# A change to a kernel

A Trainium2 kernel in raw Bass. Each change is traced through the code before it is run; then its result is given, and at the end why.

## The inputs

From the reference program:

~~~python
D_MODEL = 1024
BATCH = 1
SEQ = 256
DEPTH = 2
PLE_DIM = 256
D_FF = 2816
SB_HEADS = 8
SB_HEAD_DIM = 64
DF_HEADS = 4
DF_QK_DIM = 64
DF_V_DIM = 2 * DF_QK_DIM
SB_W = SB_HEADS * SB_HEAD_DIM
DF_QK_W = DF_HEADS * 2 * DF_QK_DIM
DF_W = DF_HEADS * DF_V_DIM
IN_SPLITS = (SB_W, SB_W, SB_W, DF_QK_W, DF_QK_W, DF_W, D_MODEL, D_MODEL)
D_IN = SB_W * 3 + DF_QK_W * 2 + DF_W + 2 * D_MODEL
BLOCK_Q = 128
ROPE_THETA = 10000.0
NORM_EPS = 1e-6
SUBLN_EPS = 1e-5
kernel_name = "hybrid_stickbreak_diffattn_macaron_trunk"
_drawn_inputs = setup_inputs
def setup_inputs(seed: int = 0) -> dict:
    key = jax.random.key(seed)
    ks = jax.random.split(key, 24)
    f32 = jnp.float32
    def w(k, shape, fan_in):
        return jax.random.normal(k, shape, f32) * (fan_in ** -0.5)
    def gain(k, n):
        return 1.0 + 0.05 * jax.random.normal(k, (DEPTH, n), f32)
    offsets = jax.random.randint(ks[2], (BATCH, 1), 0, SEQ, dtype=jnp.int32)
    positions = (jnp.arange(SEQ, dtype=jnp.int32)[None, :] + offsets).astype(jnp.int32)
    return {
        "x": jax.random.normal(ks[0], (BATCH, SEQ, D_MODEL), f32),
        "p": jax.random.normal(ks[1], (DEPTH, BATCH, SEQ, PLE_DIM), f32),
        "positions": positions,
        "ffn1_pre_g": gain(ks[3], D_MODEL),
        "ffn1_w_gu": w(ks[4], (DEPTH, D_MODEL, 2 * D_FF), D_MODEL),
        "ffn1_w_down": w(ks[5], (DEPTH, D_FF, D_MODEL), D_FF),
        "ffn1_post_g": gain(ks[6], D_MODEL),
        "mix_pre_g": gain(ks[7], D_MODEL),
        "w_in": w(ks[8], (DEPTH, D_MODEL, D_IN), D_MODEL),
        "diff_lambda": 0.1 * jax.random.normal(ks[9], (DEPTH, 4, DF_QK_DIM), f32),
        "diff_subln_g": gain(ks[10], DF_V_DIM),
        "w_branch_sb": w(ks[11], (DEPTH, SB_W, D_MODEL), SB_W),
        "w_branch_diff": w(ks[12], (DEPTH, DF_W, D_MODEL), DF_W),
        "w_out": w(ks[13], (DEPTH, D_MODEL, D_MODEL), D_MODEL),
        "mix_post_g": gain(ks[14], D_MODEL),
        "ffn2_pre_g": gain(ks[15], D_MODEL),
        "ffn2_w_gu": w(ks[16], (DEPTH, D_MODEL, 2 * D_FF), D_MODEL),
        "ffn2_w_down": w(ks[17], (DEPTH, D_FF, D_MODEL), D_FF),
        "ffn2_post_g": gain(ks[18], D_MODEL),
        "ple_pre_g": gain(ks[19], D_MODEL),
        "w_ple_gate": w(ks[20], (DEPTH, D_MODEL, D_MODEL), D_MODEL),
        "w_ple_proj": w(ks[21], (DEPTH, PLE_DIM, D_MODEL), PLE_DIM),
        "ple_post_g": gain(ks[22], D_MODEL),
    }
def setup_inputs(seed=0):
    import zlib
    import numpy as np
    out = dict(_drawn_inputs(seed))
    spreads = {}
    factors = {'ffn2_post_g': 3.184, 'ple_pre_g': 4.167}
    for name, (base, spread) in spreads.items():
        noise = np.random.default_rng([zlib.crc32(name.encode()), seed]).standard_normal(out[name].shape)
        drawn = base * np.exp(spread * noise) if base else spread * noise
        out[name] = __import__('jax').numpy.asarray(drawn.astype(out[name].dtype))
    for name, factor in factors.items():
        out[name] = (out[name] * factor).astype(out[name].dtype)
    return out
~~~

## The kernel

This version passes the check below. Parts that the changes do not touch are left out, as marked.

~~~python
import math
from contextlib import ExitStack
import numpy as np
import concourse.bass as bass
from concourse import mybir
ALU = mybir.AluOpType
ACT = mybir.ActivationFunctionType
AX_X = mybir.AxisListType.X
F32 = mybir.dt.float32
F32R = mybir.dt.float32r
BF16 = mybir.dt.bfloat16
I32 = mybir.dt.int32
P = 128
DEPTH, SEQ, D = 2, 256, 1024
PLE, FF = 256, 2816
SB_HEADS, SB_D = 8, 64
DF_HEADS, DF_D = 4, 64
DF_V = 2 * DF_D
THETA, EPS, SUB_EPS = 10000.0, 1e-6, 1e-5
NEG = -1.0e30
TT = SEQ // P
KD = D // P
FC = 256
NC = FF // FC
W = 512
SLOTS = 3
UNIT = 2048
U_FFN = 3 * NC
U_FFN1 = 0
U_WIN = U_FFN1 + U_FFN
U_BSB = U_WIN + 20
U_BDF = U_BSB + 2
U_WOUT = U_BDF + 2
U_FFN2 = U_WOUT + 4
U_PROJ = U_FFN2 + U_FFN
U_GATE = U_PROJ + 1
UNITS = U_GATE + 4
assert UNITS % SLOTS == 0
SBQ, SBK, SBV, DFQ, DFK, DFV = range(6)
SB_Z0, SB_C0, SB_P0 = 6, 7, 8
DF_Z0, DF_T0, DF_P0 = 12, 13, 14
BY_ACT = (0, 1, 3, 4, 6, 7, 8, 9)
QK_ORDER = {SBQ: 0, SBK: 1, DFQ: 2, DFK: 3}
WARM_UP = 30
MEANS = 20
HTS = NC + 1
FACTOR = (0.5, 1.0, 0.5, 1.0)
LAM_INIT = [0.8 - 0.6 * math.exp(-0.3 * n) for n in range(DEPTH)]
ROUND = 1.5 * 2.0 ** 23
TWO_PI = [6.28125, round((2 * math.pi - 6.28125) * 2 ** 21) / 2 ** 21]
TWO_PI.append(2 * math.pi - sum(TWO_PI))
PI_IN = 3.1415925
def trunk_kernel(nc, a, out):
    with ExitStack() as ctx:
        def sb(name, shape, dt=F32):
            return ctx.enter_context(nc.sbuf_tensor(name, shape, dt))
        def sem(name):
            return ctx.enter_context(nc.semaphore(name))
        ps = ctx.enter_context(nc.psum_tensor("ps", [P, 8, W], F32))
        def bank(b):
            return ps[:, b, :]
        def pair(b):
            return ps[:, b:b + 2, :].rearrange("p b n -> p (b n)")
        raw = sb("raw", [P, SLOTS, UNIT])
        w_hi = sb("w_hi", [P, SLOTS, UNIT], F32R)
        w_lo = sb("w_lo", [P, SLOTS, UNIT], F32R)
# ... lines 67 to 78 left out
        g_cols = sb("g_cols", [P, 4, (DEPTH + 1) * KD])
        g_sub = sb("g_sub", [P, DEPTH + 1])
        g_layer = sb("g_layer", [P, 33])
# ... lines 82 to 85 left out
        neg_inits = sb("neg_inits", [P, DEPTH + 1])
        neg_init = sb("neg_init", [P, 1])
# ... lines 88 to 124 left out
        ident = sb("ident", [P, P])
# ... lines 126 to 130 left out
        pos_i = sb("pos_i", [P, TT], I32)
        pos_f = sb("pos_f", [P, TT])
        freq = sb("freq", [P, 32])
        rope_c = sb("rope_c", [P, TT, 64])
        rope_s = sb("rope_s", [P, TT, 64])
# ... lines 136 to 140 left out
        g_rows = mixed_t[:, P:2 * P]
        ang, turns, cos_in = (mixed[:, 64 * n:64 * n + 64].rearrange("p (t f) -> p t f", t=TT) for n in range(3))
        raw_in = [sem(f"raw_in{s}") for s in range(SLOTS)]
        hi_ready = sem("hi_ready")
        split_done = sem("split_done")
        units_used = sem("units_used")
# ... lines 147 to 210 left out
        ple_sig = sem("ple_sig")
        ple_e = sem("ple_e")
        layer_g = sem("layer_g")
        post_in = [sem(f"post_in{s}") for s in range(2)]
        p_in = sem("p_in")
        g_in = sem("g_in")
        last_g_in = sem("last_g_in")
        lam_loaded = sem("lam_loaded")
        pos_in = sem("pos_in")
        const_id = sem("const_id")
        const_all = sem("const_all")
        cols_turned = sem("cols_turned")
        cols_kept = sem("cols_kept")
        d_lam = sem("d_lam")
        setup_step = sem("setup_step")
        angles = sem("angles")
        sines = sem("sines")
        rope_ready = sem("rope_ready")
# ... lines 229 to 233 left out
        X_BANK = ((0, 1, 2, 3), (6, 7, 0, 1), (4, 5, 2, 3), (2, 3, 0, 1), (0, 1, 2, 3))
        HT_BANK, P_BANK = 6, 7
        GU_BANK = (4, 5)
        WIN_BANK = ((4, 5), (2, 3))
        DOWN_PAIR = (0, 2)
        OUT_PAIR = (0, 6)
        Y_SB_PAIR = (4, 2)
        Y_DF_PAIR = (0, 6)
        E_PAIR = (4, 6)
        GATE_PAIR = (0, 2)
        QK_PAIR, OS_PAIR, OD_PAIR = 6, 0, 6
        SB_BANK = (0, 1)
        DF_BANK = (6, 7)
        SB_OUT = 384
        def slot(u):
            return u % SLOTS
        def wait_product(eng, done, count, i, u, t, c=0):
            if t == 0:
                eng.wait_ge(done, count)
            else:
                eng.wait_ge(units_used, UNITS * i + 3 * c + u + 1 + SLOTS)
        F_UNIT = (U_WIN - 1, U_FFN2 - 1, U_PROJ - 1, UNITS - 1)
        block = ctx.enter_context(nc.Block())
        @block.sync
        def _(sp_):
            for n, name in ((0, "ffn1_pre_g"), (1, "mix_pre_g")):
                sp_.dma_start(g_rows[2 * KD * n:2 * KD * (n + 1), :],
                              a[name].rearrange("l (k p) -> (l k) p", p=P)).then_inc(g_in, 16)
            def load(i, u, parts, c=0):
                sp_.wait_ge(split_done, UNITS * i + 3 * c + u + 1)
                for dst, src in parts:
                    sp_.dma_start(dst, src).then_inc(raw_in[slot(u)], 16)
            def load_gu(i, u, w, step, s, c=0):
                dst = raw[:, slot(u), :].rearrange("p (k g n) -> p k g n", k=4, g=2)
                rows = w[bass.ds(i, 1), s * 4 * P:(s + 1) * 4 * P, :].rearrange("o (k p) n -> p (o k) n", p=P)
                load(i, u, [(dst[:, :, g, :], rows[:, :, bass.ds(step * FC + g * FF, FC)]) for g in range(2)], c)
            def load_deep(i, u, w, row, c=0):
                dst = raw[:, slot(u), :].rearrange("p (k n) -> p k n", k=2)
                load(i, u, [(dst[:, k, :], w[bass.ds(i, 1), bass.ds(row + k * P, P), :].rearrange("o p n -> p (o n)"))
                            for k in range(2)], c)
            def load_ffn(i, u0, w_gu, w_down):
                for s in range(2):
                    load_gu(i, u0 + s, w_gu, 0, s)
                with sp_.Fori(1, NC) as c:
                    load_gu(i, u0 - 1, w_gu, c, 0, c)
                    load_gu(i, u0, w_gu, c, 1, c)
                    load_deep(i, u0 + 1, w_down, c * FC - FC, c)
                load_deep(i, u0 + U_FFN - 1, w_down, (NC - 1) * FC)
            with sp_.Fori(0, DEPTH) as i:
                load_ffn(i, U_FFN1, a["ffn1_w_gu"], a["ffn1_w_down"])
                for m in range(20):
                    dst = raw[:, slot(U_WIN + m), :].rearrange("p (k n) -> p k n", k=4)
# ... lines 286 to 291 left out
                    load_deep(i, U_BDF + s, a["w_branch_diff"], 2 * P * s)
                for s in range(4):
                    load_deep(i, U_WOUT + s, a["w_out"], 2 * P * s)
                load_ffn(i, U_FFN2, a["ffn2_w_gu"], a["ffn2_w_down"])
                load_deep(i, U_PROJ, a["w_ple_proj"], 0)
                for s in range(4):
                    load_deep(i, U_GATE + s, a["w_ple_gate"], 2 * P * s)
            for t in range(TT):
                for n in range(2):
                    sp_.wait_ge(h_ready, 16 * DEPTH + 2 * t + n + 1)
                    sp_.dma_start(out[0, t * P:(t + 1) * P, n * W:(n + 1) * W],
                                  h[:, t, n * W:(n + 1) * W]).then_inc(out_done, 16)
            sp_.wait_ge(out_done, 16 * 2 * TT)
        @block.gpsimd
        def _(pool):
            pool.memset(ident[:, :], 0.0).then_inc(blank, 1)
            pool.dma_start(g_rows[48:64, :], a["ple_pre_g"].rearrange("l (k p) -> (l k) p", p=P)
                           ).then_inc(last_g_in, 16)
            pool.dma_start(g_rows[64:66, :], a["diff_subln_g"]).then_inc(last_g_in, 16)
            pool.wait_ge(blank, 1)
            pool.affine_select(out=ident[:, :], in_=ident[:, :], compare_op=ALU.not_equal, fill=1.0,
                               base=0, pattern=[[-1, P]], channel_multiplier=1).then_inc(const_id, 1)
            for t in range(TT):
                pool.dma_start(pos_i[:, t:t + 1], a["positions"][0, t * P:(t + 1) * P].rearrange(
                    "(p o) -> p o", o=1)).then_inc(pos_in, 16)
            pool.memset(neg_half[:, :], -0.5)
            pool.memset(eps_norm[:, :], EPS)
# ... lines 319 to 335 left out
                                          compare_op=ALU.is_ge, fill=NEG, base=0, pattern=[[-1, P]],
                                          channel_multiplier=1)
            last.then_inc(const_all, 1)
            def rsqrt_mean(i, order, mean, ms, r, eps):
                pool.tensor_tensor(ms, mean, eps[:, 0:ms.shape[1]], ALU.add).then_inc(mean_done, 1)
                pool.wait_ge(mean_done, MEANS * i + order + 1)
                return pool.tensor_tensor(r, ms, neg_half[:, 0:ms.shape[1]], ALU.pow)
            def pre_norm(i, n, order):
                for t in range(TT):
                    pool.wait_ge(squared_pre, 8 * i + 2 * n + t + 1)
                    rsqrt_mean(i, order + t, mean_pre[:, t:t + 1], ms_pre[:, t:t + 1], r_pre[:, t:t + 1],
                               eps_norm).then_inc(pre_scale, 1)
            def post_norm(i, n, order):
                for t in range(TT):
                    pool.wait_ge(squared_post, 8 * i + 2 * n + t + 1)
                    rsqrt_mean(i, order + t, mean_post[:, t:t + 1], ms_post[:, t:t + 1], r_post[:, t:t + 1],
                               eps_half if FACTOR[n] == 0.5 else eps_norm).then_inc(post_scale, 1)
            def rope(i, k):
                for t in range(TT):
# ... lines 355 to 365 left out
                                       ).then_inc(rope_parts, 1)
                    pool.wait_ge(rope_parts, 4 * i + 2 * k + t + 1)
                    pool.tensor_tensor(slab[:, t, :], slab_c[:, t, :], rope_b[:, t, :], ALU.add).then_inc(roped, 1)
            with pool.Fori(0, DEPTH) as i:
                pre_norm(i, 0, 0)
                post_norm(i, 0, 2)
                pre_norm(i, 1, 4)
                pool.wait_ge(pre_scale, 8 * i + 4)
                pool.tensor_tensor(r_query[:, :], r_pre[:, :], q_factor[:, :], ALU.mult).then_inc(query_scale, 1)
                pool.wait_ge(rope_ready, 1)
                rope(i, 0)
                rope(i, 1)
                for hd in range(DF_HEADS):
# ... lines 379 to 385 left out
                post_norm(i, 3, 18)
        @block.scalar
        def _(act):
            act.dma_start(g_rows[32:48, :], a["ffn2_pre_g"].rearrange("l (k p) -> (l k) p", p=P)).then_inc(g_in, 16)
            def load_x(idx):
                rows, cols = slice(idx // 2 * P, (idx // 2 + 1) * P), slice(idx % 2 * W, (idx % 2 + 1) * W)
                act.dma_start(h[:, idx // 2, cols], a["x"][0, rows, cols]).then_inc(h_loaded[idx], 16)
            load_x(0)
            act.preload_act_table_set("silu_and_others")
            load_x(1)
            def high(i, u, gain=None, ks=4, c=0, halves=(0, 1)):
                s = slot(u)
                for half in halves:
                    if half == 0:
                        act.wait_ge(raw_in[s], 32 * (UNITS // 3) * i + 32 * c + 32 * (u // 3) + 32)
                        act.wait_ge(units_used, UNITS * i + 3 * c + u + 1)
                    pieces = 2 if ks == 4 and gain is not None else 1
                    n = UNIT // 2 // pieces
                    for k in range(pieces * half, pieces * half + pieces):
                        part = slice(k * n, (k + 1) * n)
                        if gain is None:
                            last = act.activation(w_hi[:, s, part], raw[:, s, part], ACT.Copy)
                        else:
                            g = gain + (k if ks > 1 else 0)
                            last = act.activation(w_hi[:, s, part], raw[:, s, part], ACT.Copy,
                                                  scale=g_layer[:, g:g + 1])
                    last.then_inc(hi_ready, 1)
            def high_inputs(i, q, t, halves=(0, 1)):
                for n in halves:
                    idx = 2 * t + n
                    act.wait_ge(x_turned, 20 * i + 4 * q + idx + 1)
                    act.activation(x_hi[:, 4 * n:4 * n + 4, t * P:(t + 1) * P],
                                   bank(X_BANK[q][idx]).rearrange("p (k n) -> p k n", k=4),
                                   ACT.Copy).then_inc(x_high, 1)
            def square_pre(i, n, t):
                act.wait_ge(h_ready, 16 * i + 4 * n + 2 * t + 2)
                act.activation(tmp[:, t, :], h[:, t, :], ACT.Square, scale=D ** -0.5,
                               accum_out=mean_pre[:, t:t + 1]).then_inc(squared_pre, 1)
# ... lines 424 to 447 left out
            def high_ht(i, f, c):
                act.wait_ge(ht_turned, 2 * HTS * i + HTS * f + c + 1)
                act.activation(ht_hi[:, :, :], bank(HT_BANK).rearrange("p (k n) -> p k n", k=2),
                               ACT.Copy).then_inc(ht_high, 1)
# ... lines 452 to 456 left out
            def silu(i, f, step, u, t, c=0):
                wait_product(act, gu_done, 2 * NC * i + NC * f + step + 1, i, u, t, c)
                act.activation(glu[:, t, 0, :], bank(GU_BANK[t])[:, 0:FC], ACT.Silu,
                               scale=r_pre[:, t:t + 1]).then_inc(silu_done, 1)
            def ffn(i, f, u0, g0, next_unit, loads):
# ... lines 462 to 464 left out
                act.wait_ge(pre_scale, 8 * i + 4 * f + 2)
                silu(i, f, 0, u0 + 1, 1)
                high(i, u0 + 3, g0 + 4, halves=(1,))
                loads()
                with act.Fori(1, NC - 1) as c:
                    high(i, u0 + 1, c=c)
                    high_ht(i, f, c - 1)
                    high(i, u0 + 2, g0, c=c)
                    for t in range(TT):
                        silu(i, f, c, u0, t, c)
                    high(i, u0 + 3, g0 + 4, c=c)
                high(i, u0 + 3 * NC - 2)
                high_ht(i, f, NC - 2)
                high(i, u0 + 3 * NC - 1)
                for t in range(TT):
# ... lines 480 to 584 left out
            def load_post(i, name, n, s):
                act.wait_ge(h_ready, 16 * i + 4 * n + 4)
                act.dma_start(post_g[:, s, :],
                              a[name][bass.ds(i, 1), :].rearrange("o n -> (o n)").partition_broadcast(P)
                              ).then_inc(post_in[s], 16)
            act.wait_ge(layer_g, 1)
            high_inputs(0, 0, 0, (0,))
            load_x(2)
            load_x(3)
            high(0, 0, 0)
            high_inputs(0, 0, 0, (1,))
            high(0, 1, 4)
            square_pre(0, 0, 0)
            high(0, 2, 0)
            act.wait_ge(angles, 1)
            act.activation(rope_s[:, :, 32:64], ang[:, :, :], ACT.Sin)
            act.activation(rope_c[:, :, 0:32], cos_in[:, :, :], ACT.Sin).then_inc(sines, 1)
            high_inputs(0, 0, 1)
            square_pre(0, 0, 1)
            with act.Fori(0, DEPTH) as i:
                def loads():
                    load_post(i, "ffn1_post_g", 0, 0)
                    load_post(i, "mix_post_g", 0, 1)
                    act.dma_start(lam_layer[:, :, :].rearrange("p f d -> p (f d)"),
                                  a["diff_lambda"][bass.ds(i, 1), :, :].rearrange("o f d -> (o f d)"
                                                                                  ).partition_broadcast(P)
                                  ).then_inc(lam_loaded, 16)
                    act.dma_start(p_nat[:, :, :], a["p"][bass.ds(i, 1), 0, :, :].rearrange(
                        "o (t p) n -> p (o t) n", p=P)).then_inc(p_in, 16)
# ... lines 614 to 655 left out
        def _(dve):
            dve.memset(freq[:, 0:1], 1.0).then_inc(split_done, SLOTS)
            dve.memset(freq[:, 1:2], float(np.float32(THETA ** (-1 / 32)))).then_inc(h_ready, 4)
            for j in range(2, 32):
                last = dve.memset(freq[:, j:j + 1], float(np.float32(THETA ** (-j / 32))))
            linked = [0]
            def link(ins):
                linked[0] += 1
                ins.then_inc(setup_step, 1)
                dve.wait_ge(setup_step, linked[0])
            link(last)
            dve.wait_ge(cols_turned, 1)
            dve.tensor_copy(g_cols[:, :, 0:DEPTH * KD], bank(0)[:, 0:64].rearrange("p (n k) -> p n k", n=4))
            for n in range(DEPTH):
                dve.memset(neg_inits[:, n:n + 1], -LAM_INIT[n])
                last = dve.tensor_scalar(g_sub[:, n:n + 1], bank(0)[:, 64 + n:65 + n], 1.0 - LAM_INIT[n],
                                         None, ALU.mult)
            last.then_inc(cols_kept, 1)
            dve.wait_ge(cols_kept, 1)
            def start_layer(i):
                dve.tensor_copy(neg_init[:, :], neg_inits[:, bass.ds(i, 1)])
                dve.tensor_copy(g_layer[:, 32:33], g_sub[:, bass.ds(i, 1)])
                dve.tensor_copy(g_layer[:, 0:32].rearrange("p (n k) -> p n k", n=4),
                                g_cols[:, :, bass.ds(i * KD, KD)]).then_inc(layer_g, 1)
            start_layer(0)
            def low(i, u, gain=None, ks=4, c=0, halves=(0, 1)):
                s = slot(u)
                whi = w_hi[:, s, :].bitcast(F32)
                for half in halves:
                    dve.wait_ge(hi_ready, 2 * UNITS * i + 6 * c + 2 * u + half + 1)
                    pieces = 2 if ks == 4 and gain is not None else 1
                    n = UNIT // 2 // pieces
# ... lines 688 to 693 left out
                            last = dve.scalar_tensor_tensor(out=w_lo[:, s, part], in0=raw[:, s, part],
                                                            scalar=g_layer[:, g:g + 1], in1=whi[:, part],
                                                            op0=ALU.mult, op1=ALU.subtract)
                    if half:
                        last.then_inc(split_done, 1)
            def low_inputs(i, q, t, halves=(0, 1)):
                for n in halves:
                    idx = 2 * t + n
                    dve.wait_ge(x_high, 20 * i + 4 * q + idx + 1)
                    part = (slice(None), slice(4 * n, 4 * n + 4), slice(t * P, (t + 1) * P))
                    dve.tensor_tensor(x_lo[part], bank(X_BANK[q][idx]).rearrange("p (k n) -> p k n", k=4),
                                      x_hi[part].bitcast(F32), ALU.subtract).then_inc(x_split, 1)
# ... lines 706 to 739 left out
            HALVES = [slice(0, W), slice(W, D)]
# ... lines 741 to 899 left out
                low(i, U_WIN + 27)
                low(i, U_FFN2, 16)
            low_inputs(0, 0, 0, (0,))
            low(0, 0, 0)
            low_inputs(0, 0, 0, (1,))
            low(0, 1, 4)
            dve.wait_ge(pos_in, 16 * TT)
            link(dve.tensor_copy(pos_f[:, :], pos_i[:, :]))
            for t in range(TT):
                last = dve.tensor_scalar(ang[:, t, :], freq[:, :], pos_f[:, t:t + 1], None, ALU.mult)
            link(last)
            link(dve.tensor_scalar(turns[:, :, :], ang[:, :, :], 1 / (2 * math.pi), ROUND, ALU.mult, ALU.add))
            link(dve.tensor_scalar(turns[:, :, :], turns[:, :, :], -ROUND, None, ALU.add))
            for part in TWO_PI:
                link(dve.scalar_tensor_tensor(out=ang[:, :, :], in0=turns[:, :, :], scalar=-part, in1=ang[:, :, :],
                                              op0=ALU.mult, op1=ALU.add))
            link(dve.tensor_scalar(ang[:, :, :], ang[:, :, :], PI_IN, -PI_IN, ALU.min, ALU.max))
            link(dve.scalar_tensor_tensor(out=cos_in[:, :, :], in0=ang[:, :, :], scalar=-1.0, in1=ang[:, :, :],
                                          op0=ALU.mult, op1=ALU.min))
            dve.tensor_scalar(cos_in[:, :, :], cos_in[:, :, :], math.pi / 2, None, ALU.add).then_inc(angles, 1)
            dve.wait_ge(sines, 1)
            dve.tensor_scalar(rope_s[:, :, 0:32], rope_s[:, :, 32:64], -1.0, None, ALU.mult)
            dve.tensor_copy(rope_c[:, :, 32:64], rope_c[:, :, 0:32]).then_inc(rope_ready, 1)
            low_inputs(0, 0, 1, (0,))
            low(0, 2, 0)
            low_inputs(0, 0, 1, (1,))
            with dve.Fori(0, DEPTH) as i:
                ffn(i, 0, U_FFN1, 0, lambda: low(i, U_WIN, 8))
                boundary(i, 0, 1, DOWN_PAIR, lambda n: low(i, U_WIN + 1, 12, halves=(n,)),
# ... lines 929 to 951 left out
                with dve.If(i < DEPTH - 1):
                    dve.wait_ge(split_done, UNITS * (i + 1) + SLOTS)
                    start_layer(i + 1)
                    dve.wait_ge(layer_g, i + 2)
                    low(i + 1, 0, 0)
                embed(0)
                embedded(0)
                with dve.If(i < DEPTH - 1):
                    low(i + 1, 1, 4, halves=(0,))
                    low_inputs(i + 1, 0, 0)
                embed(1)
                with dve.If(i < DEPTH - 1):
                    low(i + 1, 1, 4, halves=(1,))
                embedded(1)
                with dve.If(i < DEPTH - 1):
                    low_inputs(i + 1, 0, 1, (0,))
                    low(i + 1, 2, 0)
                    low_inputs(i + 1, 0, 1, (1,))
        @block.tensor
        def _(pe):
            pe.wait_ge(const_id, 1)
            pe.wait_ge(g_in, 16 * 3)
            pe.wait_ge(last_g_in, 16 * 2)
            pe.transpose(bank(0)[:, 0:66], g_rows[0:66, :], ident[0:66, 0:66]).then_inc(cols_turned, 1)
            pe.transpose(bank(1)[:, 0:66], g_rows[0:66, :], ident[0:66, 0:66]).then_inc(units_used, SLOTS)
            def exact(dst, x_h, x_l, w_h, w_l, first, last):
                pe.matmul(dst, x_h, w_h, start=first, stop=False)
                pe.matmul(dst, x_h, w_l, start=False, stop=False)
                return pe.matmul(dst, x_l, w_h, start=False, stop=last)
# ... lines 981 to 998 left out
            def begin(i, u, c=0):
                pe.wait_ge(split_done, UNITS * i + 3 * c + u + 1 + SLOTS)
            def turn(i, q, idx):
                t, n = idx // 2, idx % 2
                if q == 2:
                    pe.wait_ge(merged, 4 * i + idx + 1)
                    src = gates[:, 0, t, :]
                else:
                    pe.wait_ge(h_ready, 16 * i + 4 * (q - (q > 2)) + idx + 1)
                    src = h[:, t, :]
                if q == 0:
                    pe.wait_ge(h_loaded[idx], 16)
                for k in range(4):
                    mm = pe.transpose(bank(X_BANK[q][idx])[:, k * P:(k + 1) * P],
                                      src[:, (4 * n + k) * P:(4 * n + k + 1) * P], ident[:, :])
                mm.then_inc(x_turned, 1)
            def turned_at(i, q, idxs, at):
                return {k: (lambda idx=idx: turn(i, q, idx)) for idx, k in zip(idxs, at)}
            def inputs(i, q, t, n):
                pe.wait_ge(x_split, 20 * i + 4 * q + 2 * t + n + 1)
            def by_tiles(i, u, product, done=None, before=None):
                for t in range(TT):
                    for s in range(2):
                        if t == 0:
                            begin(i, u + s)
                        mm = product(s, t, (before or {}).get((s, t)))
                        if t == 1:
                            mm.then_inc(units_used, 1)
                        elif s == 1 and done is not None:
                            mm.then_inc(done, 1)
# ... lines 1029 to 1043 left out
            def ffn(i, f, q, u0, before_last):
# ... lines 1045 to 1059 left out
                def step(c, at, first=False):
                    gate_up(u0 - 1, 0, c, at)
                    turn_ht(i, f, c - 1)
                    gate_up(u0, 1, c, at)
                    down(u0 + 1, c - 1, first=first, c=at)
                def first_gate_up(s, t, before):
                    inputs(i, q, t, s)
                    return wide(slot(u0 + s), bank(GU_BANK[t]), x_hi, x_lo, 4 * s, t, s == 0, s == 1, before)
                def last_down(s, t, before):
                    if s == 0:
                        pe.wait_ge(ht_split, 2 * HTS * i + HTS * f + NC - 1)
                    else:
                        pe.wait_ge(ht_split, 2 * HTS * i + HTS * f + NC + t)
                    xh, xl = (x_hi, x_lo) if s else (ht_hi, ht_lo)
                    return deep(slot(u0 + 3 * NC - 2 + s), DOWN_PAIR[t], xh, xl, 0, t, False, s == 1, before)
                by_tiles(i, u0, first_gate_up, gu_done, {(1, 0): turned_at(i, q, (2,), (3 if q == 0 else 2,)),
                                                         (0, 1): turned_at(i, q, (3,), (1,))})
                step(1, 1, first=True)
                with pe.Fori(2, NC - 1) as c:
                    step(c, c)
# ... lines 1080 to 1237 left out
            NEXT_INPUT = {0: 1, 3: 4}
# ... lines 1239 to 1242 left out
                        mm = pe.transpose(bank(P_BANK)[:, k * SEQ + t * P:k * SEQ + (t + 1) * P],
                                          p_nat[:, t, k * P:(k + 1) * P], ident[:, :])
                mm.then_inc(p_turned, 1)
            pe.wait_ge(cols_kept, 1)
            for idx in range(2):
                turn(0, 0, idx)
            for n in range(WARM_UP):
                pe.transpose(bank(7)[:, 0:P], ident[:, :], ident[:, :])
            with pe.Fori(0, DEPTH) as i:
                ffn(i, 0, 0, U_FFN1, lambda: None)
                pe.wait_ge(const_all, 1)
# ... lines 1254 to 1273 left out
_NAMES = ["x", "p", "positions",
# ... lines 1275 to 1278 left out
def kernel(**inputs):
# ... lines 1280 to 1283 left out
    for name in _NAMES:
        x = np.ascontiguousarray(inputs[name])
        arrays[f"in_{name}"] = x
        args[name] = nc.dram_tensor(f"in_{name}", x.shape, mybir.dt.from_np(x.dtype), kind="ExternalInput").ap()
    out = nc.dram_tensor("out_h", (1, SEQ, D), F32, kind="ExternalOutput").ap()
# ... lines 1289 to 1292 left out
~~~

## The check

Each version is built for the chip and then run in the instruction-level simulator with its race detector on. The run must end, and the outputs must be finite and agree with the reference within bounds. A version can fail by a data race, a semaphore race, a deadlock, NaN or inf, wrong values, a read of memory that it has not written, or a refusal by the build. The simulator fills memory that was never written with NaN and refuses most reads of bytes that still belong to an earlier tile.

## Change 1, to the kernel above

~~~diff
--- before.py
+++ after.py
@@ -41,7 +41,7 @@
 DF_Z0, DF_T0, DF_P0 = 12, 13, 14
 BY_ACT = (0, 1, 3, 4, 6, 7, 8, 9)
 QK_ORDER = {SBQ: 0, SBK: 1, DFQ: 2, DFK: 3}
-WARM_UP = 30
+WARM_UP = (10, 10)
 MEANS = 20
 HTS = NC + 1
 FACTOR = (0.5, 1.0, 0.5, 1.0)
@@ -211,8 +211,15 @@
         ple_sig = sem("ple_sig")
         ple_e = sem("ple_e")
         layer_g = sem("layer_g")
+        first_g = sem("first_g")
+        piece_in = [[sem(f"piece_in{u}{k}") for k in range(4)] for u in range(2)]
+        piece_high = sem("piece_high")
+        piece_split = sem("piece_split")
+        freq_set = sem("freq_set")
+        folded = sem("folded")
         post_in = [sem(f"post_in{s}") for s in range(2)]
         p_in = sem("p_in")
+        first_g_in = sem("first_g_in")
         g_in = sem("g_in")
         last_g_in = sem("last_g_in")
         lam_loaded = sem("lam_loaded")
@@ -220,7 +227,6 @@
         const_id = sem("const_id")
         const_all = sem("const_all")
         cols_turned = sem("cols_turned")
-        cols_kept = sem("cols_kept")
         d_lam = sem("d_lam")
         setup_step = sem("setup_step")
         angles = sem("angles")
@@ -252,13 +258,13 @@
                 eng.wait_ge(done, count)
             else:
                 eng.wait_ge(units_used, UNITS * i + 3 * c + u + 1 + SLOTS)
+        GAIN_BANK = (4, 5)
         F_UNIT = (U_WIN - 1, U_FFN2 - 1, U_PROJ - 1, UNITS - 1)
         block = ctx.enter_context(nc.Block())
         @block.sync
         def _(sp_):
-            for n, name in ((0, "ffn1_pre_g"), (1, "mix_pre_g")):
-                sp_.dma_start(g_rows[2 * KD * n:2 * KD * (n + 1), :],
-                              a[name].rearrange("l (k p) -> (l k) p", p=P)).then_inc(g_in, 16)
+            sp_.dma_start(g_rows[0:2 * KD, :], a["ffn1_pre_g"].rearrange("l (k p) -> (l k) p", p=P)
+                          ).then_inc(first_g_in, 16)
             def load(i, u, parts, c=0):
                 sp_.wait_ge(split_done, UNITS * i + 3 * c + u + 1)
                 for dst, src in parts:
@@ -271,15 +277,23 @@
                 dst = raw[:, slot(u), :].rearrange("p (k n) -> p k n", k=2)
                 load(i, u, [(dst[:, k, :], w[bass.ds(i, 1), bass.ds(row + k * P, P), :].rearrange("o p n -> p (o n)"))
                             for k in range(2)], c)
-            def load_ffn(i, u0, w_gu, w_down):
+            def load_pieces(u):
+                for k in range(4):
+                    rows = a["ffn1_w_gu"][0, (4 * u + k) * P:(4 * u + k + 1) * P, :].rearrange("p (g n) -> p g n", g=2)
+                    sp_.dma_start(raw[:, u, k * W:(k + 1) * W].rearrange("p (g n) -> p g n", g=2),
+                                  rows[:, :, 0:FC]).then_inc(piece_in[u][k], 16)
+            def load_first(i, u0, w_gu):
                 for s in range(2):
                     load_gu(i, u0 + s, w_gu, 0, s)
+            def load_ffn(i, u0, w_gu, w_down):
                 with sp_.Fori(1, NC) as c:
                     load_gu(i, u0 - 1, w_gu, c, 0, c)
                     load_gu(i, u0, w_gu, c, 1, c)
                     load_deep(i, u0 + 1, w_down, c * FC - FC, c)
                 load_deep(i, u0 + U_FFN - 1, w_down, (NC - 1) * FC)
-            with sp_.Fori(0, DEPTH) as i:
+            for u in range(2):
+                load_pieces(u)
+            for i in range(DEPTH):
                 load_ffn(i, U_FFN1, a["ffn1_w_gu"], a["ffn1_w_down"])
                 for m in range(20):
                     dst = raw[:, slot(U_WIN + m), :].rearrange("p (k n) -> p k n", k=4)
@@ -292,10 +306,13 @@
                     load_deep(i, U_BDF + s, a["w_branch_diff"], 2 * P * s)
                 for s in range(4):
                     load_deep(i, U_WOUT + s, a["w_out"], 2 * P * s)
+                load_first(i, U_FFN2, a["ffn2_w_gu"])
                 load_ffn(i, U_FFN2, a["ffn2_w_gu"], a["ffn2_w_down"])
                 load_deep(i, U_PROJ, a["w_ple_proj"], 0)
                 for s in range(4):
                     load_deep(i, U_GATE + s, a["w_ple_gate"], 2 * P * s)
+                if i < DEPTH - 1:
+                    load_first(i + 1, U_FFN1, a["ffn1_w_gu"])
             for t in range(TT):
                 for n in range(2):
                     sp_.wait_ge(h_ready, 16 * DEPTH + 2 * t + n + 1)
@@ -305,12 +322,12 @@
         @block.gpsimd
         def _(pool):
             pool.memset(ident[:, :], 0.0).then_inc(blank, 1)
-            pool.dma_start(g_rows[48:64, :], a["ple_pre_g"].rearrange("l (k p) -> (l k) p", p=P)
-                           ).then_inc(last_g_in, 16)
-            pool.dma_start(g_rows[64:66, :], a["diff_subln_g"]).then_inc(last_g_in, 16)
             pool.wait_ge(blank, 1)
             pool.affine_select(out=ident[:, :], in_=ident[:, :], compare_op=ALU.not_equal, fill=1.0,
                                base=0, pattern=[[-1, P]], channel_multiplier=1).then_inc(const_id, 1)
+            pool.dma_start(g_rows[64:66, :], a["diff_subln_g"]).then_inc(last_g_in, 16)
+            pool.dma_start(g_rows[48:64, :], a["ple_pre_g"].rearrange("l (k p) -> (l k) p", p=P)
+                           ).then_inc(last_g_in, 16)
             for t in range(TT):
                 pool.dma_start(pos_i[:, t:t + 1], a["positions"][0, t * P:(t + 1) * P].rearrange(
                     "(p o) -> p o", o=1)).then_inc(pos_in, 16)
@@ -336,6 +353,23 @@
                                           compare_op=ALU.is_ge, fill=NEG, base=0, pattern=[[-1, P]],
                                           channel_multiplier=1)
             last.then_inc(const_all, 1)
+            linked = [0]
+            def link(ins):
+                linked[0] += 1
+                ins.then_inc(setup_step, 1)
+                pool.wait_ge(setup_step, linked[0])
+            pool.wait_ge(pos_in, 16 * TT)
+            pool.wait_ge(freq_set, 1)
+            link(pool.tensor_copy(pos_f[:, :], pos_i[:, :]))
+            for t in range(TT):
+                last = pool.tensor_scalar(ang[:, t, :], freq[:, :], pos_f[:, t:t + 1], None, ALU.mult)
+            link(last)
+            link(pool.tensor_scalar(turns[:, :, :], ang[:, :, :], 1 / (2 * math.pi), ROUND, ALU.mult, ALU.add))
+            link(pool.tensor_scalar(turns[:, :, :], turns[:, :, :], -ROUND, None, ALU.add))
+            for part in TWO_PI:
+                link(pool.tensor_scalar(cos_in[:, :, :], turns[:, :, :], -part, None, ALU.mult))
+                link(pool.tensor_tensor(ang[:, :, :], cos_in[:, :, :], ang[:, :, :], ALU.add))
+            pool.tensor_scalar(ang[:, :, :], ang[:, :, :], PI_IN, -PI_IN, ALU.min, ALU.max).then_inc(folded, 1)
             def rsqrt_mean(i, order, mean, ms, r, eps):
                 pool.tensor_tensor(ms, mean, eps[:, 0:ms.shape[1]], ALU.add).then_inc(mean_done, 1)
                 pool.wait_ge(mean_done, MEANS * i + order + 1)
@@ -366,13 +400,16 @@
                                        ).then_inc(rope_parts, 1)
                     pool.wait_ge(rope_parts, 4 * i + 2 * k + t + 1)
                     pool.tensor_tensor(slab[:, t, :], slab_c[:, t, :], rope_b[:, t, :], ALU.add).then_inc(roped, 1)
+            pool.wait_ge(sines, 1)
+            pool.tensor_scalar(rope_s[:, :, 0:32], rope_s[:, :, 32:64], -1.0, None, ALU.mult).then_inc(rope_ready, 1)
+            pool.tensor_copy(rope_c[:, :, 32:64], rope_c[:, :, 0:32]).then_inc(rope_ready, 1)
             with pool.Fori(0, DEPTH) as i:
                 pre_norm(i, 0, 0)
                 post_norm(i, 0, 2)
                 pre_norm(i, 1, 4)
                 pool.wait_ge(pre_scale, 8 * i + 4)
                 pool.tensor_tensor(r_query[:, :], r_pre[:, :], q_factor[:, :], ALU.mult).then_inc(query_scale, 1)
-                pool.wait_ge(rope_ready, 1)
+                pool.wait_ge(rope_ready, 2)
                 rope(i, 0)
                 rope(i, 1)
                 for hd in range(DF_HEADS):
@@ -386,18 +423,20 @@
                 post_norm(i, 3, 18)
         @block.scalar
         def _(act):
-            act.dma_start(g_rows[32:48, :], a["ffn2_pre_g"].rearrange("l (k p) -> (l k) p", p=P)).then_inc(g_in, 16)
             def load_x(idx):
                 rows, cols = slice(idx // 2 * P, (idx // 2 + 1) * P), slice(idx % 2 * W, (idx % 2 + 1) * W)
                 act.dma_start(h[:, idx // 2, cols], a["x"][0, rows, cols]).then_inc(h_loaded[idx], 16)
             load_x(0)
+            load_x(1)
+            for n, name in ((1, "mix_pre_g"), (2, "ffn2_pre_g")):
+                act.dma_start(g_rows[2 * KD * n:2 * KD * (n + 1), :],
+                              a[name].rearrange("l (k p) -> (l k) p", p=P)).then_inc(g_in, 16)
             act.preload_act_table_set("silu_and_others")
-            load_x(1)
             def high(i, u, gain=None, ks=4, c=0, halves=(0, 1)):
                 s = slot(u)
                 for half in halves:
                     if half == 0:
-                        act.wait_ge(raw_in[s], 32 * (UNITS // 3) * i + 32 * c + 32 * (u // 3) + 32)
+                        act.wait_ge(raw_in[s], 32 * (UNITS // 3) * i + 32 * c + 32 * (u // 3) + (32 if s == 2 else 0))
                         act.wait_ge(units_used, UNITS * i + 3 * c + u + 1)
                     pieces = 2 if ks == 4 and gain is not None else 1
                     n = UNIT // 2 // pieces
@@ -410,6 +449,12 @@
                             last = act.activation(w_hi[:, s, part], raw[:, s, part], ACT.Copy,
                                                   scale=g_layer[:, g:g + 1])
                     last.then_inc(hi_ready, 1)
+            def high_piece(u, k):
+                part = slice(k * W, (k + 1) * W)
+                act.wait_ge(piece_in[u][k], 16)
+                act.activation(w_hi[:, u, part], raw[:, u, part], ACT.Copy,
+                               scale=g_layer[:, 4 * u + k:4 * u + k + 1]
+                               ).then_inc(hi_ready if k % 2 else piece_high, 1)
             def high_inputs(i, q, t, halves=(0, 1)):
                 for n in halves:
                     idx = 2 * t + n
@@ -465,7 +510,6 @@
                 act.wait_ge(pre_scale, 8 * i + 4 * f + 2)
                 silu(i, f, 0, u0 + 1, 1)
                 high(i, u0 + 3, g0 + 4, halves=(1,))
-                loads()
                 with act.Fori(1, NC - 1) as c:
                     high(i, u0 + 1, c=c)
                     high_ht(i, f, c - 1)
@@ -473,6 +517,7 @@
                     for t in range(TT):
                         silu(i, f, c, u0, t, c)
                     high(i, u0 + 3, g0 + 4, c=c)
+                loads()
                 high(i, u0 + 3 * NC - 2)
                 high_ht(i, f, NC - 2)
                 high(i, u0 + 3 * NC - 1)
@@ -587,20 +632,26 @@
                 act.dma_start(post_g[:, s, :],
                               a[name][bass.ds(i, 1), :].rearrange("o n -> (o n)").partition_broadcast(P)
                               ).then_inc(post_in[s], 16)
+            high_inputs(0, 0, 0, (0,))
+            act.wait_ge(first_g, 1)
+            high_piece(0, 0)
+            load_x(2)
+            high_piece(0, 1)
+            high_inputs(0, 0, 0, (1,))
+            high_piece(0, 2)
+            load_x(3)
+            high_piece(0, 3)
+            for k in range(4):
+                high_piece(1, k)
+            high_inputs(0, 0, 1, (0,))
+            square_pre(0, 0, 0)
+            high_inputs(0, 0, 1, (1,))
+            square_pre(0, 0, 1)
+            high(0, 2, 0)
             act.wait_ge(layer_g, 1)
-            high_inputs(0, 0, 0, (0,))
-            load_x(2)
-            load_x(3)
-            high(0, 0, 0)
-            high_inputs(0, 0, 0, (1,))
-            high(0, 1, 4)
-            square_pre(0, 0, 0)
-            high(0, 2, 0)
             act.wait_ge(angles, 1)
             act.activation(rope_s[:, :, 32:64], ang[:, :, :], ACT.Sin)
             act.activation(rope_c[:, :, 0:32], cos_in[:, :, :], ACT.Sin).then_inc(sines, 1)
-            high_inputs(0, 0, 1)
-            square_pre(0, 0, 1)
             with act.Fori(0, DEPTH) as i:
                 def loads():
                     load_post(i, "ffn1_post_g", 0, 0)
@@ -658,26 +709,37 @@
             dve.memset(freq[:, 1:2], float(np.float32(THETA ** (-1 / 32)))).then_inc(h_ready, 4)
             for j in range(2, 32):
                 last = dve.memset(freq[:, j:j + 1], float(np.float32(THETA ** (-j / 32))))
-            linked = [0]
-            def link(ins):
-                linked[0] += 1
-                ins.then_inc(setup_step, 1)
-                dve.wait_ge(setup_step, linked[0])
-            link(last)
+            last.then_inc(freq_set, 1)
+            gains = [bank(b) for b in GAIN_BANK]
             dve.wait_ge(cols_turned, 1)
-            dve.tensor_copy(g_cols[:, :, 0:DEPTH * KD], bank(0)[:, 0:64].rearrange("p (n k) -> p n k", n=4))
-            for n in range(DEPTH):
-                dve.memset(neg_inits[:, n:n + 1], -LAM_INIT[n])
-                last = dve.tensor_scalar(g_sub[:, n:n + 1], bank(0)[:, 64 + n:65 + n], 1.0 - LAM_INIT[n],
-                                         None, ALU.mult)
-            last.then_inc(cols_kept, 1)
-            dve.wait_ge(cols_kept, 1)
+            dve.tensor_copy(g_layer[:, 0:KD], gains[0][:, 0:KD]).then_inc(first_g, 1)
+            dve.wait_ge(first_g, 1)
+            def keep_gains():
+                dve.wait_ge(cols_turned, 2)
+                dve.tensor_copy(g_cols[:, :, 0:DEPTH * KD], gains[1][:, 0:64].rearrange("p (n k) -> p n k", n=4))
+                dve.tensor_copy(g_layer[:, KD:4 * KD].rearrange("p (n k) -> p n k", n=3),
+                                gains[1][:, 2 * KD:8 * KD].rearrange("p (n l k) -> p n l k", n=3, l=2)[:, :, 0, :])
+                for n in range(DEPTH):
+                    dve.memset(neg_inits[:, n:n + 1], -LAM_INIT[n])
+                    dve.tensor_scalar(g_sub[:, n:n + 1], gains[1][:, 64 + n:65 + n], 1.0 - LAM_INIT[n], None, ALU.mult)
+                dve.memset(neg_init[:, :], -LAM_INIT[0])
+                dve.tensor_scalar(g_layer[:, 32:33], gains[1][:, 64:65], 1.0 - LAM_INIT[0], None, ALU.mult
+                                  ).then_inc(layer_g, 1)
             def start_layer(i):
                 dve.tensor_copy(neg_init[:, :], neg_inits[:, bass.ds(i, 1)])
                 dve.tensor_copy(g_layer[:, 32:33], g_sub[:, bass.ds(i, 1)])
                 dve.tensor_copy(g_layer[:, 0:32].rearrange("p (n k) -> p n k", n=4),
                                 g_cols[:, :, bass.ds(i * KD, KD)]).then_inc(layer_g, 1)
-            start_layer(0)
+            def low_piece(u, k):
+                part = slice(k * W, (k + 1) * W)
+                if k % 2:
+                    dve.wait_ge(hi_ready, 2 * u + k // 2 + 1)
+                else:
+                    dve.wait_ge(piece_high, 2 * u + k // 2 + 1)
+                dve.scalar_tensor_tensor(out=w_lo[:, u, part], in0=raw[:, u, part],
+                                         scalar=g_layer[:, 4 * u + k:4 * u + k + 1],
+                                         in1=w_hi[:, u, part].bitcast(F32), op0=ALU.mult, op1=ALU.subtract
+                                         ).then_inc(split_done if k == 3 else piece_split, 1)
             def low(i, u, gain=None, ks=4, c=0, halves=(0, 1)):
                 s = slot(u)
                 whi = w_hi[:, s, :].bitcast(F32)
@@ -900,29 +962,21 @@
                 low(i, U_WIN + 27)
                 low(i, U_FFN2, 16)
             low_inputs(0, 0, 0, (0,))
-            low(0, 0, 0)
+            low_piece(0, 0)
+            low_piece(0, 1)
             low_inputs(0, 0, 0, (1,))
-            low(0, 1, 4)
-            dve.wait_ge(pos_in, 16 * TT)
-            link(dve.tensor_copy(pos_f[:, :], pos_i[:, :]))
-            for t in range(TT):
-                last = dve.tensor_scalar(ang[:, t, :], freq[:, :], pos_f[:, t:t + 1], None, ALU.mult)
-            link(last)
-            link(dve.tensor_scalar(turns[:, :, :], ang[:, :, :], 1 / (2 * math.pi), ROUND, ALU.mult, ALU.add))
-            link(dve.tensor_scalar(turns[:, :, :], turns[:, :, :], -ROUND, None, ALU.add))
-            for part in TWO_PI:
-                link(dve.scalar_tensor_tensor(out=ang[:, :, :], in0=turns[:, :, :], scalar=-part, in1=ang[:, :, :],
-                                              op0=ALU.mult, op1=ALU.add))
-            link(dve.tensor_scalar(ang[:, :, :], ang[:, :, :], PI_IN, -PI_IN, ALU.min, ALU.max))
-            link(dve.scalar_tensor_tensor(out=cos_in[:, :, :], in0=ang[:, :, :], scalar=-1.0, in1=ang[:, :, :],
-                                          op0=ALU.mult, op1=ALU.min))
+            low_piece(0, 2)
+            keep_gains()
+            low_piece(0, 3)
+            for k in range(4):
+                low_piece(1, k)
+            low_inputs(0, 0, 1)
+            dve.wait_ge(folded, 1)
+            dve.scalar_tensor_tensor(out=cos_in[:, :, :], in0=ang[:, :, :], scalar=-1.0, in1=ang[:, :, :],
+                                     op0=ALU.mult, op1=ALU.min).then_inc(folded, 1)
+            dve.wait_ge(folded, 2)
             dve.tensor_scalar(cos_in[:, :, :], cos_in[:, :, :], math.pi / 2, None, ALU.add).then_inc(angles, 1)
-            dve.wait_ge(sines, 1)
-            dve.tensor_scalar(rope_s[:, :, 0:32], rope_s[:, :, 32:64], -1.0, None, ALU.mult)
-            dve.tensor_copy(rope_c[:, :, 32:64], rope_c[:, :, 0:32]).then_inc(rope_ready, 1)
-            low_inputs(0, 0, 1, (0,))
             low(0, 2, 0)
-            low_inputs(0, 0, 1, (1,))
             with dve.Fori(0, DEPTH) as i:
                 ffn(i, 0, U_FFN1, 0, lambda: low(i, U_WIN, 8))
                 boundary(i, 0, 1, DOWN_PAIR, lambda n: low(i, U_WIN + 1, 12, halves=(n,)),
@@ -969,11 +1023,6 @@
                     low_inputs(i + 1, 0, 1, (1,))
         @block.tensor
         def _(pe):
-            pe.wait_ge(const_id, 1)
-            pe.wait_ge(g_in, 16 * 3)
-            pe.wait_ge(last_g_in, 16 * 2)
-            pe.transpose(bank(0)[:, 0:66], g_rows[0:66, :], ident[0:66, 0:66]).then_inc(cols_turned, 1)
-            pe.transpose(bank(1)[:, 0:66], g_rows[0:66, :], ident[0:66, 0:66]).then_inc(units_used, SLOTS)
             def exact(dst, x_h, x_l, w_h, w_l, first, last):
                 pe.matmul(dst, x_h, w_h, start=first, stop=False)
                 pe.matmul(dst, x_h, w_l, start=False, stop=False)
@@ -1016,10 +1065,10 @@
                 return {k: (lambda idx=idx: turn(i, q, idx)) for idx, k in zip(idxs, at)}
             def inputs(i, q, t, n):
                 pe.wait_ge(x_split, 20 * i + 4 * q + 2 * t + n + 1)
-            def by_tiles(i, u, product, done=None, before=None):
+            def by_tiles(i, u, product, done=None, before=None, whole=True):
                 for t in range(TT):
                     for s in range(2):
-                        if t == 0:
+                        if t == 0 and whole:
                             begin(i, u + s)
                         mm = product(s, t, (before or {}).get((s, t)))
                         if t == 1:
@@ -1062,8 +1111,21 @@
                     turn_ht(i, f, c - 1)
                     gate_up(u0, 1, c, at)
                     down(u0 + 1, c - 1, first=first, c=at)
+                def piece(s, k, then):
+                    def wait():
+                        if k < 3:
+                            pe.wait_ge(piece_split, 3 * s + k + 1)
+                        else:
+                            begin(i, u0 + s)
+                        if then:
+                            then()
+                    return wait
                 def first_gate_up(s, t, before):
                     inputs(i, q, t, s)
+                    if f == 0 and t == 0:
+                        before = dict(before or {})
+                        for k in range(4):
+                            before[k] = piece(s, k, before.get(k))
                     return wide(slot(u0 + s), bank(GU_BANK[t]), x_hi, x_lo, 4 * s, t, s == 0, s == 1, before)
                 def last_down(s, t, before):
                     if s == 0:
@@ -1073,7 +1135,7 @@
                     xh, xl = (x_hi, x_lo) if s else (ht_hi, ht_lo)
                     return deep(slot(u0 + 3 * NC - 2 + s), DOWN_PAIR[t], xh, xl, 0, t, False, s == 1, before)
                 by_tiles(i, u0, first_gate_up, gu_done, {(1, 0): turned_at(i, q, (2,), (3 if q == 0 else 2,)),
-                                                         (0, 1): turned_at(i, q, (3,), (1,))})
+                                                         (0, 1): turned_at(i, q, (3,), (1,))}, f != 0)
                 step(1, 1, first=True)
                 with pe.Fori(2, NC - 1) as c:
                     step(c, c)
@@ -1243,11 +1305,20 @@
                         mm = pe.transpose(bank(P_BANK)[:, k * SEQ + t * P:k * SEQ + (t + 1) * P],
                                           p_nat[:, t, k * P:(k + 1) * P], ident[:, :])
                 mm.then_inc(p_turned, 1)
-            pe.wait_ge(cols_kept, 1)
+            def warm_up(n):
+                for _ in range(n):
+                    pe.transpose(bank(7)[:, 0:P], ident[:, :], ident[:, :])
+            pe.wait_ge(const_id, 1)
+            pe.wait_ge(first_g_in, 16)
+            pe.transpose(bank(GAIN_BANK[0])[:, 0:16], g_rows[0:16, :], ident[0:16, 0:16]).then_inc(cols_turned, 1)
+            warm_up(WARM_UP[0])
             for idx in range(2):
                 turn(0, 0, idx)
-            for n in range(WARM_UP):
-                pe.transpose(bank(7)[:, 0:P], ident[:, :], ident[:, :])
+            pe.wait_ge(g_in, 16 * 2)
+            pe.wait_ge(last_g_in, 16 * 2)
+            pe.transpose(bank(GAIN_BANK[1])[:, 0:66], g_rows[0:66, :], ident[0:66, 0:66]).then_inc(cols_turned, 1)
+            pe.transpose(bank(7)[:, 0:66], g_rows[0:66, :], ident[0:66, 0:66]).then_inc(units_used, SLOTS)
+            warm_up(WARM_UP[1])
             with pe.Fori(0, DEPTH) as i:
                 ffn(i, 0, 0, U_FFN1, lambda: None)
                 pe.wait_ge(const_all, 1)
~~~

### Trace

1. The diff, hunk by hunk.
 - `WARM_UP` becomes a pair. New semaphores are `first_g`, `piece_in[2][4]`, `piece_high`, `piece_split`, `freq_set`, `folded` and `first_g_in`. `cols_kept` goes.
 - `GAIN_BANK = (4, 5)`.
 - Sync: only `ffn1_pre_g` is loaded first. `load_pieces(u)` loads layer 0's units 0 and 1 in quarters, with no `raw_in`. The layer loop becomes a Python loop, and `load_first` is split off.
 - Pool: gain loads move after the identity. The angle chain (`ang`, `turns`) and the rope table copies move here.
 - ACT: gain loads move, the `raw_in` threshold is altered, `high_piece` is added, `loads()` moves below the inner loop, and start-up is reordered.
 - DVE: `keep_gains`, `low_piece`, and a reordered start-up.
 - PE: start-up moves to the end of the definitions, `by_tiles` gets `whole`, and `first_gate_up` gets `piece` waits for `f == 0`.
 - Left out in whole or part: `wide`'s body, `ffn`, `embed`, `embedded`, `gate_up`, `boundary` and others.

2. `raw_in` thresholds. Units 0 and 1 of layer 0 no longer increment `raw_in[0]` or `raw_in[1]`. Unit 3 (slot 0) waits 32*(3//3)+0 = 32, and its own two DMAs are the first to bring 32. Unit 4 (`u=1, c=1`) waits 32+0. Unit 2 (slot 2) waits 32 and unit 5 waits 32+32 = 64. In layer 1 the base `32 * (UNITS // 3) * i` exceeds the old count by the same missing 32 for slots 0 and 1. The arithmetic is consistent.

3. Sync's first waited load: `load_gu(i, u0 - 1, w_gu, c, 0, c)` with c=1 waits `split_done` >= 0+3-1+1 = 3, which `then_inc(split_done, SLOTS)` on the first memset gives. Unit 3 waits 4, so raw slot 0 is rewritten only after `low_piece(0, 3)`. The last load of layer 0 is `load_first(1, ...)`, after the four gate loads, the same unit order as before.

4. Layer 0 hand-off. `high_piece` increments `piece_high` for k=0,2 and `hi_ready` for k=1,3. `low_piece(1, 3)` waits `hi_ready` >= 2+1+1 = 4, the fourth odd piece; `low_piece(1, 2)` waits `piece_high` >= 4, the fourth even one. `piece_split` ends at 6 and `split_done` at 3+2 = 5. PE waits 1, 2, 3 and `begin(0,0)` = 4 for unit 0, then 4, 5, 6 and `begin(0,1)` = 5 for unit 1. Every quarter is covered in layer 0.

5. Gains. `first_g` follows the copy of `gains[0][:, 0:KD]` from bank 4, before any piece. `keep_gains` writes `g_layer[:, 8:32]` and column 32 while ACT reads columns 0..7, so the bytes are disjoint. PE overwrites bank 4 only after `piece_split` >= 1, which lies after the copy on DVE. PE overwrites bank 5 at t=1, after `begin(0,0)`, and `low_piece(0, 3)` follows `keep_gains`. `layer_g` is 1 after `keep_gains` and 2 after `start_layer(1)`, which matches `i + 2`.

6. Could start-up deadlock? PE turns idx 0 and 1, then the second gain transpose, which releases `keep_gains`. ACT's `high_inputs(0, 0, 1, (0,))` needs idx 2, turned at (s=1, t=0), k=3 after `begin(0,1)`. That needs `low_piece(1, 3)`, which DVE issues before `low_inputs(0, 0, 1)`. Idx 3 is turned at (0,1), k=1, after `inputs` wants `x_split` >= 3, the first half of that `low_inputs`. `angles` needs Pool's `folded`, and Pool waits only for `pos_in`, `freq_set` and its own earlier increments (`blank`, `setup_step`). No cycle appears.

7. Angle chain on Pool. Operands are in SBUF, and `link` separates each dependent step. The t=0 product of `ang` is not itself counted; only `last` is. Its reader stands behind `link(last)`'s wait on the t=1 product, a later Pool compute instruction, and that awaited increment covers the t=0 product before it as well. The DVE leg waits `folded` 1, then its own second increment. `rope_ready` is now awaited at 2, one per table copy.

8. `loads()` moved below the inner `Fori`. It still precedes the close of that FFN on ACT, and `load_post` waits `h_ready` values already reached. Consumers in left-out lines are not judged.

9. Does the PE side hold in layer 1? `piece` has no `i`:
 `if k < 3: pe.wait_ge(piece_split, 3 * s + k + 1)`.
 Only `low_piece` raises `piece_split`, and `low_piece` runs only in start-up. At i=1 it stands at 6, so all six waits pass at once. `whole` is `f != 0`, False here, so `by_tiles` calls no `begin` at t=0 either. What protects each quarter must therefore be something else.

10. Unit 0 of layer 1 (s=0). `inputs(1, 0, 0, 0)` waits `x_split` >= 21. DVE's order at the end of layer 0 is `low(i + 1, 0, 0)`, `embed(0)`, `embedded(0)`, `low(i + 1, 1, 4, halves=(0,))`, `low_inputs(i + 1, 0, 0)`, `embed(1)`, `low(i + 1, 1, 4, halves=(1,))`, `embedded(1)`. The 21st increment comes after all of unit 0 on the DVE, a strict FIFO. Unit 0 is covered by accident of that order.

11. Unit 1 (s=1). `inputs(1, 0, 0, 1)` waits `x_split` >= 22, still from `low_inputs(i + 1, 0, 0)`. That covers half 0 of unit 1, columns 0..1023, i.e. k=0 and k=1. Half 1, columns 1024..2047, is written by `low(i + 1, 1, 4, halves=(1,))`, two instructions groups later on DVE. At k=2 the PE wait is `piece_split` >= 3+2+1 = 6, already met. `begin(1, 1)`, which wants `split_done` >= UNITS+1+1+3, comes only at k=3.

12. Could another wait reach PE before k=2? The turn of idx 2, which wants `h_ready` 16+3 and so `embedded(1)`, sits at k=3 for q=0: `(3 if q == 0 else 2,)`. Idx 0 and 1 want `h_ready` 17 and 18, which are the t=0 halves and precede unit 1's half 1. `begin(1, 0)` at s=0, k=3 asks only for unit 0. PE's earlier gate and embedding products feed `embed(1)`; they do not wait on it. `wide`'s body is left out, but it received its readiness from the dictionary and, before the change, from `begin` in `by_tiles`.

13. The same gap touches the high part: ACT's half 1 of unit 1 writes `w_hi[:, 1, 1024:1536]`, and PE learns of it only through `split_done`. Both `w_hi` and `w_lo` of the third quarter are thus written by ACT and DVE with no order against PE's k=2 matmuls. The old `begin(i, u + s)` before each t=0 product closed precisely this, and it was removed for f=0 at every i.

14. Weighing. Start-up, counts and banks close. The certain defect is in layer 1's first gate/up: with DEPTH = 2 it is always reached. PE can read stale weights of unit 1, quarter k=2; finite wrong numbers could follow, but the unordered accesses to `w_hi` and `w_lo` in SBUF are met first by the race detector. The forecast is a data race.

Verdict before the run: it fails with a data race (chance of passing: 6 in 100).

### Result

The version failed with a data race.

~~~text
RaceCondition: Single-core race (core 0)
READ(w_lo) without proper synchronization with prior op WRITE(w_lo) which is DVE instruction #602, but this READ is only synchronized with DVE instructions through #600.
Prior Instruction I-2990 : DVE TensorScalarPtr wait:S[hi_ready]>=R[DVE_tmp_2987] out=[dt.float32r@w_lo_set+3072:[[6144, 128], [1, 512]]] in=[dt.float32@raw_set+3072:[[6144, 128], [1, 512]], dt.float32@g_layer_set+6:[[33, 128], [1, 1]], dt.float32@w_hi_set+3072:[[6144, 128], [1, 512]]] op0=AluOpType.mult reverse0=False op1=AluOpType.subtract reverse1=False apply_transpose=False is_tensor_scalar_addr=False is_scalar_tensor_tensor=True is_tensor_tensor_scan=False negate_second_output=False 
Current Instruction I-3117 :  PE Matmult out=[dt.float32@ps_set+2048:[[4096, 128], [1, 512]]] in=[dt.float32r@w_lo_set+3072:[[6144, 128], [1, 512]], dt.float32r@x_hi_set+1536:[[2048, 128], [1, 128]]] start_tensor_calc=False stop_tensor_calc=False tile_size=(128, 128) tile_position=(0, 0) 
~~~

## Trying a fix

Steps 9 and 11 found this: `w_lo_set+3072` is slot 1, third quarter, `x_hi_set+1536` chunk 6; DVE #602 writes, PE is synchronized through #600. Quarter waits must cover the whole unit in layer 1, yet keep layer 0 piecewise; `piece` knows both. Unit 0 gets it too.

~~~diff
--- before.py
+++ after.py
@@ -1116,4 +1116,5 @@
                         if k < 3:
                             pe.wait_ge(piece_split, 3 * s + k + 1)
+                            pe.wait_ge(split_done, (UNITS + 1) * i + u0 + s + SLOTS)
                         else:
                             begin(i, u0 + s)
~~~

With `U_FFN1` 0, the added wait asks 3 and 4 in layer 0, counts already due before each unit, so quarters still start singly. In layer 1 it asks UNITS + 4 and UNITS + 5, exactly `begin`'s counts, before k=0. The former version waited there too, so a deadlock is unlikely. The formula fits DEPTH = 2 only. Layer 0 ran clean; a second fault later in layer 1 remains the main risk. Chance of passing: 88 in 100.

The patched version passed the check.

The run confirms that the added wait closes the reported race; the patched version was not run on a chip. It cures the fault but adds more order than needed. "Quarter waits must cover the whole unit in layer 1" is too strong: k=0 and k=1 of unit 1 need half 0, k=2 the first piece of half 1. `x_split` already orders half 0 and unit 0. Given up in layer 1 is starting k=0 and k=1 of unit 1 before half 1 is done, and k=2 before its last piece; layer 0's quarters remain. That the wait stands ahead of each quarter's matmuls rests on `wide`, whose body is left out.

## Why change 1 failed

A wait orders a read after a write when the count it asks for can be reached only after that write. `piece_split` reached 6 at start-up, so its waits order nothing that is written for layer 1. In the passing kernel `begin(i, u + s)` before every t=0 product, scaled by `UNITS * i`, protected this read.

A chip would be exposed too: the Trainium skill's architecture page says the engines run independently and unsynchronised access to the same memory is a real hazard, so PE may read stale weights.

The trace in hindsight. The forecast was right. Steps 9 and 11 decided it, and the message confirms them for w_lo; the patched version passes once the layer's own count is awaited.

Step 13 goes further than the evidence: its `w_hi` race is not in the message. `exact` reads `w_h` before `w_l`, so the `w_hi` read of the same quarter likely came first and was not flagged, which speaks against that half of the step; ACT's order there is left out. Its "only through `split_done`" does not follow from the code either: `low_inputs` waits for ACT's `x_high` before it raises `x_split`, so PE's `x_split` wait also orders whatever ACT wrote before that `x_high`. Step 14 repeats the `w_hi` claim. Steps 12 and 13 rest partly on left-out lines, `wide` among them. The result settles the doubt in step 12 for w_lo: no unseen wait ordered the pair. The passing run shows no second fault.

To carry over. When a per-unit wait is replaced by finer piece counts inside a loop body, check that the new threshold scales with the loop index and that every iteration's producer raises the new semaphore, not just the start-up one; otherwise each read needs another wait whose count follows the write, as `x_split` does here for unit 0.
